# A change to a kernel

A Trainium2 kernel in Tile. Each change is traced through the code before it is run; then its result is given, and at the end why.

## The inputs

From the reference program:

~~~python
D_MODEL = 2048
BATCH = 1
SEQ = 256
DEPTH = 1
DEC_BATCH = 8
DEC_SEQ = 8
PAST_LEN = 2048
PAGE_SIZE = 128
MIX_WIDTH = D_MODEL
LRU_WIDTH = MIX_WIDTH // 2
LRU_BLOCKS = 8
LRU_BLOCK = LRU_WIDTH // LRU_BLOCKS
CONV_WIDTH = 4
LRU_C = 8.0
RWKV_WIDTH = MIX_WIDTH - LRU_WIDTH
RWKV_HEAD = 64
RWKV_HEADS = RWKV_WIDTH // RWKV_HEAD
DECAY_LORA = 64
A_LORA = 64
G_LORA = 160
SHIFT_WIDTH = 3 * RWKV_WIDTH + DECAY_LORA + A_LORA + G_LORA
P_TOTAL = 2 * LRU_WIDTH + SHIFT_WIDTH
RWKV_SPLITS = [RWKV_WIDTH, 2 * RWKV_WIDTH, 3 * RWKV_WIDTH,
               3 * RWKV_WIDTH + DECAY_LORA, 3 * RWKV_WIDTH + DECAY_LORA + A_LORA]
DECAY_SCALE = math.exp(-0.5)
N_MEM = 256
X_HEADS = 4
X_HEAD_DIM = D_MODEL // X_HEADS
D_FF = 4 * D_MODEL
LN_EPS = 1e-5
GN_EPS = 64e-5
ALPHA = (2 * DEPTH) ** 0.25
BETA = (8 * DEPTH) ** -0.25
kernel_name = "hymba_rglru_rwkv7_memxattn_step"
~~~

The reference program's inputs, by name, type and shape:

~~~text
x_prompt: float32 [1, 256, 2048]
x_sample: float32 [8, 8, 2048]
mem_prompt: float32 [1, 256, 2048]
cache_mem_k: float32 [1, 8, 256, 4, 512]
cache_mem_v: float32 [1, 8, 256, 4, 512]
state_lru_h: float32 [1, 8, 1024]
state_lru_conv: float32 [1, 8, 3, 1024]
state_rwkv_S: float32 [1, 8, 16, 64, 64]
state_rwkv_shift: float32 [1, 8, 3360]
w_in: float32 [1, 2048, 5408]
lru_conv_w: float32 [1, 4, 1024]
lru_conv_b: float32 [1, 1024]
lru_wa: float32 [1, 8, 128, 128]
lru_ba: float32 [1, 1024]
lru_wx: float32 [1, 8, 128, 128]
lru_bx: float32 [1, 1024]
lru_L: float32 [1, 1024]
rwkv_mu: float32 [1, 3360]
rwkv_w0: float32 [1, 1024]
rwkv_w_up: float32 [1, 64, 1024]
rwkv_a0: float32 [1, 1024]
rwkv_a_up: float32 [1, 64, 1024]
rwkv_g_up: float32 [1, 160, 1024]
rwkv_k_k: float32 [1, 1024]
rwkv_k_a: float32 [1, 1024]
rwkv_r_k: float32 [1, 16, 64]
rwkv_ln_w: float32 [1, 1024]
rwkv_ln_b: float32 [1, 1024]
w_out: float32 [1, 2048, 2048]
ln1_g: float32 [1, 2048]
ln1_b: float32 [1, 2048]
xa_wq: float32 [1, 2048, 2048]
xa_wk: float32 [1, 2048, 2048]
xa_wv: float32 [1, 2048, 2048]
xa_wo: float32 [1, 2048, 2048]
ln2_g: float32 [1, 2048]
ln2_b: float32 [1, 2048]
mlp_w1: float32 [1, 2048, 8192]
mlp_w2: float32 [1, 8192, 2048]
ln3_g: float32 [1, 2048]
ln3_b: float32 [1, 2048]
~~~

## The kernel

This version passes the check below. Parts that the changes do not touch are left out, as marked.

~~~python
import math
from contextlib import ExitStack
import numpy as np
import concourse.bass as bass
import concourse.tile as tile
from concourse import mybir
F32 = mybir.dt.float32
F32R = mybir.dt.float32r
AF = mybir.ActivationFunctionType
ALU = mybir.AluOpType
AX = mybir.AxisListType
PSUM = bass.MemoryType.PSUM
DRAM = bass.MemoryType.DRAM
D = 2048
NTOK = 320
NP = 256
KT = 16
HD = 64
NPAIR = 8
ALPHA = 2.0 ** 0.25
DECAY = math.exp(-0.5)
LN_EPS = 1e-5
GN_EPS = 64e-5
XSCALE = 512 ** -0.5
LRU_C = 8.0
T_CODE = [24, 25, 26]
WIN_TILES = []
# ... lines 28 to 30 left out
def _groups(n, first):
    g, m = [], 0
    while m < n:
        s = first if m == 0 else 1
        g.append((m, s))
        m += s
    return g
G_IN = _groups(len(WIN_TILES), 4)
G_SQ = _groups(16, 4)
G_V = [(0, 4), (4, 4), (8, 4), (12, 4)]
G_WO = [(0, 4), (4, 2)] + [(m, 1) for m in range(6, 16)]
C_ID, C_BO, C_ONE, C_ML, C_MU = 0, 128, 256, 384, 384 + 320
C_BM = C_MU + 256
C_MB = C_BM + 8
C_N = C_MB + 64
def _const_block():
# ... lines 47 to 49 left out
    c[:, C_BO:C_BO + 128] = (p[:, None] // 64 == p[None, :] // 64)
    c[:, C_ONE:C_ONE + 128] = 1.0
    t = np.arange(64)
    low = (t[:, None] > t[None, :]).astype(np.float32)
    same = (t[:, None] // 8 == t[None, :] // 8).astype(np.float32)
    up, upi = low.T, low.T + np.eye(64, dtype=np.float32)
    ml = np.stack([low] * 4 + [low * same], 1)
    mu = np.stack([np.stack([up, upi], 1), np.stack([up * same, upi * same], 1)], 1)
    c[:, C_ML:C_ML + 320] = np.tile(ml.reshape(64, 320), (2, 1))
    c[:, C_MU:C_MU + 256] = np.tile(mu.reshape(64, 256), (2, 1))
    c[:, C_BM:C_BM + 8] = (p[:, None] % 64 // 8 == np.arange(8)[None, :])
    off = (t[:, None] // 32 == t[None, :] // 32) & (t[:, None] // 16 > t[None, :] // 16)
    c[:, C_MB:C_MB + 64] = np.tile(off, (2, 1))
    return c
VEC = {}
_n = 0
for _name, _w in (("mu", 27), ("w0", 8), ("a0", 8), ("kk", 8), ("ka", 8), ("rk", 8), ("lnw", 8), ("lnb", 8),
                  ("cw0", 8), ("cw1", 8), ("cw2", 8), ("cw3", 8), ("cb", 8), ("ba", 8), ("bx", 8), ("lam", 8),
                  ("g1", 16), ("b1", 16), ("g2", 16), ("b2", 16), ("g3", 16), ("b3", 16),
                  ("h0", 64), ("sh", 216), ("cv", 192)):
    VEC[_name] = _n
    _n += _w
NVEC = _n
DER = {}
_n = 0
for _name, _w in (("w0h", 8), ("a0h", 8), ("ka2", 8), ("ka1", 8), ("nba", 8), ("bxh", 8), ("sp8", 8), ("nsp8", 8),
                  ("t0", 8), ("t1", 8), ("t2", 8), ("t3", 8), ("eps", 1), ("geps", 1), ("mdec", 1), ("pdec", 1)):
    DER[_name] = _n
    _n += _w
NDER = _n
NTMP = 18
NPB = 3
MARGIN = 0.3
QUEUE = 0.7
KSTEP = 0.0
class Sched:
    def __init__(self):
        self.clock = 0.0
        self.free = {"V": 0.0, "A": 0.0, "G": 0.0}
        self.tasks = []
        self.cur = None
        self.poll = lambda: None
    def account(self, e, op, a, k):
        out = a[0] if a else k["out"]
        n = 1
        for d in out.shape[1:]:
            n *= d
        if e == "T":
            m = a[1].shape[-1]
            if a[1].dtype == F32R:
                c = max(n / 2400.0, 0.107)
            else:
                c = max(m / 128 * 0.214, 4 * n / 2400.0)
                c *= 0.3 if m <= 32 else 0.75 if m <= 64 else 1.0
            self.clock += c
            if self.cur is not None:
                self.cur.t = max(self.cur.t, self.clock + 0.2)
            return
        if e == "V":
            c = 0.06 + 5.5e-3 * n if op == "reciprocal" else 0.12 + 1.06e-3 * n
        elif e == "A":
            c = 0.22 + 0.75e-3 * n
        else:
            c = 0.15 + 2.1e-3 * n
        t = self.clock if self.cur is None else max(self.clock, self.cur.t)
        end = max(self.free[e], t) + c
        self.free[e] = end
        if self.cur is not None:
            self.cur.t = end + 0.1
    def dma(self, t=2.5):
        if self.cur is not None:
            self.cur.t = max(self.clock, self.cur.t) + t
    def add(self, gen, name=None, after=0.0, eng=None):
        self.tasks.append(Task(gen, name, self.clock + after, eng is None, eng))
    def run(self, gen, name=None):
        task = Task(gen, name, self.clock)
        self.tasks.append(task)
        self.step(task)
    def alive(self, name):
        return any(t.name == name for t in self.tasks)
    def step(self, task):
        prev, self.cur = self.cur, task
        task.t = max(task.t, self.clock)
        try:
            x = next(task.gen)
            task.pe = x == PE
            task.eng = x if x in self.free else None
            if isinstance(x, float):
                task.t = max(task.t, self.clock) + x
        except StopIteration:
            self.tasks.remove(task)
        self.cur = prev
    def tick(self, budget=2.0):
        c0 = self.clock
        self.poll()
        moved = True
        while moved:
            moved = False
            for task in list(self.tasks):
                if task not in self.tasks:
                    continue
                if task.pe:
                    ok = task.t + MARGIN <= self.clock and self.clock - c0 <= budget
                else:
                    ok = task.t <= self.clock + 0.1
                    if task.eng:
                        ok = ok and self.free[task.eng] <= self.clock + QUEUE
                if ok:
                    self.step(task)
                    moved = True
    def drain(self, upto=None):
        while self.tasks and (upto is None or self.alive(upto)):
            t = min(self.tasks, key=lambda t: t.t)
            if t.pe:
                self.clock = max(self.clock, t.t)
            self.step(t)
class Task:
    def __init__(self, gen, name, t, pe=True, eng=None):
        self.gen, self.name, self.t, self.pe, self.eng = gen, name, t, pe, eng
PE = "PE"
class Eng:
    def __init__(self, eng, e, sch):
        self._x = (eng, e, sch)
    def __getattr__(self, op):
        eng, e, sch = self._x
        f = getattr(eng, op)
        def call(*a, **k):
            r = f(*a, **k)
            sch.account(e, op, a, k)
            return r
        return call
class Stream:
    def __init__(self, nc, sch, A, V, G, raw, hp, lp, srcs, ahead_load, ahead_conv):
        self.nc, self.sch, self.A, self.V, self.G = nc, sch, A, V, G
        self.raw, self.hp, self.lp = raw, hp, lp
        self.srcs = srcs
        self.al, self.ac = ahead_load, ahead_conv
        self.n_load = self.n_conv = 0
        self.r, self.c = {}, {}
        self.on_pool = lambda k: False
        self.pend = []
        sch.poll = self.poll
    def poll(self, upto=None):
        while self.pend:
            k, t, h, l, when = self.pend[0]
            if when > self.sch.clock and (upto is None or k > upto):
                return
            self.pend.pop(0)
            cur, self.sch.cur = self.sch.cur, None
            if self.on_pool(k):
                self.G.tensor_tensor(l, t, h.bitcast(F32), op=ALU.subtract)
            else:
                self.V.tensor_sub(l, t, h.bitcast(F32))
            self.sch.cur = cur
    def load(self):
        k = self.n_load
        t = self.raw.tile([128, 1024], F32, name="wraw")
        self.nc.sync.dma_start(t, self.srcs[k])
        self.r[k] = t
        self.n_load += 1
    def conv(self):
        k = self.n_conv
        t = self.r.pop(k)
        h = self.hp.tile([128, 1024], F32R, name="wh")
        l = self.lp.tile([128, 1024], F32R, name="wl")
        cur, self.sch.cur = self.sch.cur, None
        self.A.copy(h, t)
        self.sch.cur = cur
        self.pend.append((k, t, h, l, self.sch.free["A"]))
        self.c[k] = (h, l)
        self.n_conv += 1
    def get(self, i):
        while self.n_load < min(len(self.srcs), i + 1 + self.al):
            self.load()
        while self.n_conv < min(self.n_load, i + 1 + min(i, self.ac)):
            self.conv()
        self.poll(i)
        return self.c.pop(i)
def body(ctx, tc, I, O):
    nc = tc.nc
    ctx.enter_context(tc.manual_schedule())
    sch = Sched()
    V, A, G, T = (Eng(e, n, sch) for e, n in ((nc.vector, "V"), (nc.scalar, "A"), (nc.gpsimd, "G"), (nc.tensor, "T")))
    mult, add, sub, mx = ALU.mult, ALU.add, ALU.subtract, ALU.max
    cst = ctx.enter_context(tc.tile_pool(name="cst", bufs=1))
    up = ctx.enter_context(tc.tile_pool(name="units", bufs=1))
    rawp = ctx.enter_context(tc.tile_pool(name="wraw", bufs=4))
    hp = ctx.enter_context(tc.tile_pool(name="wh", bufs=3))
    lp = ctx.enter_context(tc.tile_pool(name="wl", bufs=3))
    psp = ctx.enter_context(tc.tile_pool(name="ps", bufs=8, space=PSUM))
    drp = ctx.enter_context(tc.tile_pool(name="dr", bufs=1, space=DRAM))
    def ax():
        return psp.tile([128, 512], F32, name="ps")
    K = cst.tile([128, C_N], F32, name="K")
    W = cst.tile([128, NVEC], F32, name="W")
    E = cst.tile([128, NDER], F32, name="E")
# ... lines 246 to 248 left out
    ML = K[:, C_ML:C_ML + 320].rearrange("p (c s) -> p c s", c=5)
    MU = K[:, C_MU:C_MU + 256].rearrange("p (c a t) -> p c a t", c=2, a=2)
    BM = K[:, C_BM:C_BM + 8]
    MB = K[:, C_MB:C_MB + 64]
    def vec(name, i, w=1):
        return W[:, VEC[name] + i:VEC[name] + i + w]
    def der(name, i=0, w=1):
        return E[:, DER[name] + i:DER[name] + i + w]
    sh_out = cst.tile([128, 27, 9], F32, name="sh_out")
    cv_out = cst.tile([128, 8, 9, 3], F32, name="cv_out")
    h_out = cst.tile([128, 8, 9], F32, name="h_out")
    srcs = []
    base = {}
    def reg(key, name, i0, n):
        base[key] = len(srcs)
        srcs.extend(I[name][i0 + i] for i in range(n))
    reg("w_in", "w_in", 0, 2 * len(WIN_TILES))
    reg("wk", "wk", 0, 32)
    reg("wv", "wv", 0, 24)
# ... lines 268 to 276 left out
    def mm_piece(i, p, g, act, N, ps, after=None):
# ... lines 278 to 292 left out
    def mm_group(first, g, act, N, after=None):
        ps = [ax() for _ in range(g)]
        for p in range(2 * g):
            mm_piece(first + p, p, g, act, N, ps, after)
        return ps
    def linear(name, groups, act, N, epilogue, last=None):
        pos = base[name]
        for m0, g in groups:
            ps = mm_group(pos, g, act, N, last if (m0, g) == groups[-1] else None)
            pos += 2 * g
            for i in range(g):
                epilogue(m0 + i, ps[i])
    def unit(i, n=NTOK, dt=F32R):
        return up.tile([128, 4, n], dt, tag=f"u{i}", name=f"u{i}")
    class Act:
        def __init__(self, units, n=NTOK, prod=None):
            self.H = [None] * 4
            self.L = [None] * 4
            self.units, self.n, self.prod = units, n, prod
            self.made = 0
            self.ahead = 2
        def need(self, kt):
            if self.prod is not None:
                while self.made <= min(kt, KT - 1):
                    self.prod(self.made)
                    self.made += 1
        def _get(self, kt):
            q = kt // 4
            if self.H[q] is None:
                self.H[q] = self.units[2 * q](self.n)
                self.L[q] = self.units[2 * q + 1](self.n)
            return q, kt % 4
        def h(self, kt):
            q, r = self._get(kt)
            return self.H[q][:, r, :]
        def l(self, kt):
            q, r = self._get(kt)
            return self.L[q][:, r, :]
        def __call__(self, kt):
            return self.h(kt), self.l(kt)
        def put(self, kt, raw, pool=False):
            h, l = self(kt)
            A.copy(h, raw)
            if pool:
                G.tensor_tensor(l, raw, h.bitcast(F32), op=sub)
            else:
                V.tensor_sub(l, raw, h.bitcast(F32))
    U = [lambda n, i=i: unit(i, n) for i in range(12)]
    Yraw = [unit(8 + i, dt=F32) for i in range(4)]
    def yt(m):
        return Yraw[m // 4][:, m % 4, :]
    def derive():
# ... lines 345 to 370 left out
        V.tensor_mul(t2, t2, t0)
        V.tensor_scalar(t3, lam, -1.0, 0.0, op0=mult, op1=mx)
        V.scalar_tensor_tensor(t3, t2, 2.0, t3, op0=mult, op1=add)
        V.tensor_scalar(der("sp8", 0, 8), t3, LRU_C, None, op0=mult)
        V.tensor_scalar(der("nsp8", 0, 8), t3, -LRU_C, None, op0=mult)
    mk = drp.tile([16, 128, NP], F32, name="mk")
    mv = drp.tile([128, 2, D], F32, name="mv")
    with ExitStack() as mx_ctx:
        tp = mx_ctx.enter_context(tc.tile_pool(name="tmp", bufs=NTMP))
        pp = mx_ctx.enter_context(tc.tile_pool(name="pair", bufs=NPB))
        p2 = mx_ctx.enter_context(tc.tile_pool(name="pair2", bufs=2))
        p1 = mx_ctx.enter_context(tc.tile_pool(name="one", bufs=1))
        def tmp(n=NTOK):
            return tp.tile([128, 352], F32, name="t")[:, :n]
        xr = {}
        def x_tile(kt):
            xr[kt] = t = tmp()
            nc.sync.dma_start(t, I["x"][kt // 2][:, kt % 2, :])
            if kt % 2 and st.n_load < 4:
                st.load()
            if kt == 7:
                nc.sync.dma_start(W, I["vecs"])
                nc.sync.dma_start(K, I["cst"])
        def x_prod(kt):
            while len(xr) < min(kt + 4, KT):
                x_tile(len(xr))
            X.put(kt, xr[kt], pool=kt % 2 == 1)
            if kt == 12:
                sch.add(derive(), "der", 1.0)
        X = Act(U[0:8], prod=x_prod)
        x_tile(0)
        st.load()
        code = p1.tile([128, NTOK], F32, name="code")
        sg = p1.tile([128, 2, NTOK], F32, name="sg")
        d1 = p1.tile([128, NTOK], F32, name="d1")
        nc.gpsimd.memset(d1, 0.0)
        MS = 64 * 16 + 16
        bm = [drp.tile([45 * MS], F32, name=f"bm{i}") for i in range(2)]
        bx = [drp.tile([45 * MS], F32, name=f"bx{i}") for i in range(2)]
        for i in range(2):
            nc.gpsimd.dma_start(bx[i][0:40960].rearrange("(p n) -> p n", p=128), d1)
            nc.gpsimd.dma_start(bx[i][40960:40960 + 5760].rearrange("(p n) -> p n", p=128), d1[:, :45])
        def blocks(t, h):
            return bass.AP(tensor=t.tensor, offset=t.offset + 4 * h * MS, ap=[[64, 64], [8 * MS, 5], [1, 64]])
        def diag(t):
            return bass.AP(tensor=t.tensor, offset=t.offset, ap=[[MS, 40], [64, 16], [1, 16]])
# ... lines 417 to 433 left out
        def codes(i, ps):
            z = tmp()
            yield from shifted(24 + i, ps, z)
            yield
            if i == 0:
                A.activation(code[0:64], z[0:64], AF.Tanh)
                A.copy(code[64:128], z[64:128])
            else:
                o = sg[:, i - 1, :]
                A.activation(o, z, AF.Tanh, scale=0.5)
                yield
                V.tensor_scalar(o, o, 0.5, 0.5, op0=mult, op1=add)
        def starts(ap):
            return [ap[:, 0:NP].rearrange("p (c t) -> p c t", t=64)[:, :, 0],
                    ap[:, NP:NTOK].rearrange("p (b t) -> p b t", t=8)[:, :, 0]]
        def c5(ap):
            return ap.rearrange("p (c t) -> p c t", t=64)
        HS = (slice(0, 64), slice(64, 128))
        LW = {}
        def loras(p):
            LW[p] = p2.tile([128, 128], F32, name="lw")
            nc.sync.dma_start(LW[p], I["lora"][p, :, 0])
        def mm(o, a, b, start=True, stop=True):
            T.matmul(o, a, b, start=start, stop=stop, skip_group_check=True)
        def rwkv(p, zr, zk, zv):
            while sch.alive("codes"):
                yield 0.5
            lw = LW.pop(p)
# ... lines 462 to 485 left out
            kk = k2
            V.tensor_scalar(kk, pn[:, :NTOK], 1e-24, None, op0=mx)
            yield PE
            pb = ax()
# ... lines 490 to 492 left out
            bv = pp.tile([128, NTOK], F32, name="bv")
# ... lines 494 to 501 left out
            AR = pp.tile([128, 5, 2, 64], F32, name="AR")
            BK = p1.tile([128, 5, 2, 64], F32, name="BK")
# ... lines 504 to 513 left out
            M1 = pp.tile([128, 5, 64], F32, name="M1")
# ... lines 515 to 518 left out
            PT = pp.tile([128, 12], F32, name="PT")
# ... lines 520 to 527 left out
            BT = pp.tile([128, 4, 2, 64], F32, name="BT")
# ... lines 529 to 535 left out
            VT = pp.tile([128, 4, 64], F32, name="VT")
# ... lines 537 to 543 left out
            N1 = pp.tile([128, 4, 64], F32, name="N1")
# ... lines 545 to 552 left out
            MN = pp.tile([128, 4, 2, 64], F32, name="MN")
# ... lines 554 to 557 left out
            G4 = pp.tile([128, 2, 2, 64], F32, name="G4")
            B4 = pp.tile([128, 2, 64], F32, name="B4")
            UV = pp.tile([128, 2, 64], F32, name="UV")
            p4 = []
            for i, h in enumerate(HS):
                p4.append(ax())
                mm(p4[i][:, 0:128], BK[h, 4, :, :], AR[h, 4, :, :])
                mm(p4[i][:, 128:192], BK[h, 4, :, :], ident[h, h])
                mm(p4[i][64:128, 192:256], zv[h, 256:320], ident[h, h])
            yield
            for i in range(2):
                V.tensor_mul(G4[:, i], p4[i][:, 0:128].rearrange("p (a t) -> p a t", a=2), MU[:, 1])
                A.copy(B4[:, i], p4[i][:, 128:192])
                A.copy(UV[64:128, i], p4[i][64:128, 192:256])
            while sch.alive(("rwkv", p - 2)):
                yield 1.0
            lg = p2.tile([128, 2, 128], F32, name="lg")
            nc.sync.dma_start(lg, I["lora"][p, :, 1:3])
            S0 = p2.tile([128, 8, 64], F32, name="S0")
            nc.sync.dma_start(S0, I["S0"][p])
            while "XT" not in inv:
                yield 1.0
            XT = inv["XT"]
# ... lines 581 to 584 left out
            S = None
            for c in range(4):
                pr = ax()
                for h in HS:
                    if c:
                        mm(pr[h, 0:64], AR[h, c, 0, :], S[h, :], True, False)
                    mm(pr[h, 0:64], MN[h, c, 0, :], VT[h, c, :], not c, True)
                R = p2.tile([128, 64], F32, name="R")
                V.tensor_copy(R, pr[:, 0:64])
                if c:
                    ts_ = p2.tile([128, 64], F32, name="ts")
                    G.tensor_scalar(ts_, S, PT[:, c:c + 1], None, op0=mult)
                yield PE
                for h in HS:
                    mm(pr[h, 64:128], XT[h, c, :], R[h, :])
                Uc = p2.tile([128, 64], F32, name="U")
                V.tensor_copy(Uc, pr[:, 64:128])
                yield PE
                for h in HS:
                    mm(pr[h, 128:192], BT[h, c, 0, :], Uc[h, :], True, False)
                    mm(pr[h, 128:192], BT[h, c, 1, :], VT[h, c, :], False, True)
                Sn = p2.tile([128, 64], F32, name="S")
                if c:
                    V.scalar_tensor_tensor(Sn, pr[:, 128:192], PT[:, c:c + 1], ts_, op0=mult, op1=add)
                else:
                    V.tensor_scalar(Sn, pr[:, 128:192], PT[:, 0:1], None, op0=mult)
                for h in HS:
                    q = po[h, c * 64:c * 64 + 64]
# ... lines 613 to 616 left out
                S = Sn
                yield PE
            nc.gpsimd.dma_start(O["Sp"][p], S)
            o = tmp()
            A.copy(o[:, :NP], po[:, :NP])
            while "po" not in smp:
                yield 1.0
            A.copy(o[:, NP:NTOK], smp["po"][:, 0:64])
# ... lines 625 to 648 left out
        def invert(p, M1, res):
            b = p % 2
            yield
            for h in range(2):
                nc.sync.dma_start(blocks(bm[b], h), M1[HS[h]])
            sch.dma()
            Mp = p1.tile([40, 16, 16], F32, name="Mp")
            Xp = p1.tile([40, 16, 16], F32, name="Xp")
            tt = p1.tile([40, 64], F32, name="tt")
            yield
            nc.sync.dma_start(Mp, diag(bm[b]))
            sch.dma()
            Mb = p1.tile([128, 5, 64], F32, name="Mb")
            nc.gpsimd.tensor_tensor(Mb, M1, MB[:, None, :].to_broadcast([128, 5, 64]), op=mult)
            nc.gpsimd.memset(Xp, 0.0)
            nc.gpsimd.memset(Xp.rearrange("p t s -> p (t s)")[:, 0:256:17], 1.0)
            yield
            for j in range(15):
# ... lines 667 to 671 left out
                if j % 5 == 4:
                    yield
            nc.sync.dma_start(diag(bx[b]), Xp)
            sch.dma()
            yield
            Xn = p1.tile([128, 5, 64], F32, name="Xn")
            for h in range(2):
                nc.sync.dma_start(Xn[HS[h]], blocks(bx[b], h))
            sch.dma()
            XT = p2.tile([128, 5, 64], F32, name="XT")
# ... lines 682 to 684 left out
            Q = [slice(32 * g, 32 * g + 32) for g in range(4)]
# ... lines 686 to 690 left out
            Z = p1.tile([128, 5, 32], F32, name="Z")
# ... lines 692 to 709 left out
            Z = p1.tile([128, 5, 32], F32, name="Z")
# ... lines 711 to 722 left out
        def sample(p, S0, AR, XT, G4, B4, UV, PT, res):
            lo = HS[1]
            RO = p1.tile([128, 2, 2, 64], F32, name="RO")
            ro = []
            for i, h in enumerate(HS):
                ro.append(ax())
                for b in range(8):
                    mm(ro[i][lo, b * 16:b * 16 + 16], S0[h, b, :], AR[h, 4, :, b * 8:b * 8 + 8])
# ... lines 731 to 734 left out
            yield PE
            pr = ax()
            for i, h in enumerate(HS):
                mm(pr[h, 0:64], RO[lo, i, 0, :], ident[lo, lo], True, False)
                mm(pr[h, 0:64], G4[lo, i, 0, :], UV[lo, i, :], False, True)
            R = p1.tile([128, 64], F32, name="R4")
            V.tensor_copy(R, pr[:, 0:64])
            yield PE
            for i, h in enumerate(HS):
# ... lines 744 to 747 left out
            um = [p1.tile([128, 8, 64], F32, name=f"um{i}") for i in range(2)]
# ... lines 749 to 767 left out
            G.tensor_tensor(S0, S0, PT[:, 4:12].unsqueeze(2).to_broadcast([128, 8, 64]), op=mult)
            nc.gpsimd.dma_start(O["Ss"][p], S0)
        lru = {}
        def lru_load(i):
            if i < 8:
                lru["w", i] = p2.tile([128, 2, 128], F32, name="lruw")
                nc.sync.dma_start(lru["w", i], I["lru_w"][i])
        def lru_task(i, ue):
            lw = lru.pop(("w", i))
# ... lines 777 to 785 left out
            V.scalar_tensor_tensor(xc[:, NP:NTOK].rearrange("p (b t) -> p b t", t=8), us[:, :, 3:11], vec("cw3", i),
                                   cx[:, 259:347].rearrange("p (b t) -> p b t", t=11)[:, :, 0:8], op0=mult, op1=add)
            nc.gpsimd.tensor_copy(cv_out[:, i, 0, :], ue[:, 256:259])
            nc.gpsimd.tensor_copy(cv_out[:, i, 1:9, :], us[:, :, 8:11])
            yield PE
            pa, px = ax(), ax()
# ... lines 792 to 815 left out
            t8 = p1.tile([128, 8], F32, name="t8")
# ... lines 817 to 821 left out
            V.tensor_tensor_scan(h, a, r, 0.0, op0=mult, op1=add)
            nc.gpsimd.tensor_copy(h_out[:, i, 0:1], h[:, 255:256])
            nc.gpsimd.tensor_copy(h_out[:, i, 1:9], h[:, NP:NTOK].rearrange("p (b t) -> p b t", t=8)[:, :, 7])
            while ("u", i) not in lru:
                yield 1.0
            u = lru.pop(("u", i))
# ... lines 828 to 839 left out
        def on_win(m, ps):
# ... lines 841 to 855 left out
            elif kind == "x":
# ... lines 857 to 863 left out
                sch.add(lru_task(i, ue), ("lru", i), 1.0)
            else:
                u = tmp()
                A.copy(u, ps[:, :NTOK])
# ... lines 868 to 870 left out
        def mem_prod(kt):
            t = tmp(NP)
            nc.sync.dma_start(t, I["mem"][kt // 4][:, kt % 4, :])
            Mm.put(kt, t, pool=kt % 2 == 1)
        Mm = Act(U[0:8], NP, prod=mem_prod)
        linear("w_in", G_IN, X, NTOK, on_win, lambda kt: Mm.need(kt) if kt % 4 == 3 and kt < 15 else None)
        st.on_pool = lambda k: False
        def on_k(m, ps):
            t = tmp(NP)
            A.copy(t, ps[:, :NP])
            nc.gpsimd.dma_start(mk[m], t)
            nc.gpsimd.dma_start(O["mem_k"][m], t)
        linear("wk", G_SQ, Mm, NP, on_k)
        sch.drain()
        nc.gpsimd.dma_start(O["shift"], sh_out)
        nc.gpsimd.dma_start(O["conv"], cv_out)
        nc.gpsimd.dma_start(O["lru_h"], h_out)
    def v_group(g, first, pool):
        ps = [ax() for _ in range(2)]
        for p in range(8):
            h, l = st.get(first + p)
            for j in range(2):
                kt = 2 * p + j
                wh, wl = h[:, j * 512:j * 512 + 512], l[:, j * 512:j * 512 + 512]
                for m in range(2):
                    sch.tick()
                    s = slice(m * 128, m * 128 + 128)
                    T.matmul(ps[m], Mm.h(kt)[:, s], wh, start=(kt == 0), stop=False)
                    T.matmul(ps[m], Mm.h(kt)[:, s], wl, start=False, stop=False)
                    T.matmul(ps[m], Mm.l(kt)[:, s], wh, start=False, stop=(kt == KT - 1))
        for m in range(2):
            t = pool.tile([128, 512], F32, name="av", bufs=1)
            A.copy(t, ps[m])
            nc.gpsimd.dma_start(mv[:, m, g * 512:g * 512 + 512], t)
            nc.gpsimd.dma_start(O["mem_v"][:, m, g * 512:g * 512 + 512], t)
    class Norm:
        def __init__(self, pool, gname, bname, dt):
            self.d = dt
            self.s1 = pool.tile([128, NTOK], F32, name="s1", bufs=1)
            self.s2 = pool.tile([128, NTOK], F32, name="s2", bufs=1)
            self.cb = pool.tile([128, NTOK], F32, name="cb", bufs=1)
            self.pool, self.gn, self.bn = pool, gname, bname
        def at(self, m):
            return self.d[m // 4][:, m % 4, :]
        def seen(self, m):
# ... lines 916 to 931 left out
            else:
                q = self.pool.tile([128, NTOK], F32, name="sq", bufs=2)
                A.activation(q, d, AF.Square)
                if m < KT - 1:
                    G.tensor_tensor(self.s1, self.s1, d, op=add)
                    G.tensor_tensor(self.s2, self.s2, q, op=add)
                else:
                    T.matmul(self.p1, ones, d, start=False, stop=True)
                    T.matmul(self.p2, ones, q, start=False, stop=True)
                    A.activation(der("t0"), der("eps"), AF.Sqrt)
        def add(self, m):
            sch.run(self.seen(m), self.gn if m < KT - 1 else None)
        def finish(self):
            rs = self.s2
            A.activation(self.cb, self.p1, AF.Square, scale=1.0 / D)
            V.scalar_tensor_tensor(rs, self.p2, 1.0 / D, self.cb, op0=mult, op1=sub)
            A.activation(self.s1, self.p1, AF.Copy, scale=1.0 / D)
            A.activation(rs, rs, AF.Sqrt, bias=der("eps"))
            V.reciprocal(rs, rs)
        def out(self, m, pool=False):
            d = self.at(m)
            e = G if pool else V
            e.tensor_tensor(d, d, self.s1, op=sub)
            e.tensor_tensor(d, d, self.s2, op=mult)
            A.activation(d, d, AF.Identity, scale=vec(self.gn, m), bias=vec(self.bn, m))
            return d
    def normed(nm, Xa, name):
        Xa.prod = lambda m: sch.drain((name, m))
        def make(m):
            d = nm.at(m)
            V.tensor_sub(d, d, nm.s1)
            V.tensor_mul(d, d, nm.s2)
            yield "A"
            A.activation(d, d, AF.Identity, scale=vec(nm.gn, m), bias=vec(nm.bn, m))
            A.copy(Xa.h(m), d)
            yield "G"
            G.tensor_tensor(Xa.l(m), d, Xa.h(m).bitcast(F32), op=sub)
        for m in range(KT):
            sch.add(make(m), (name, m), sch.free["V"] - sch.clock, "V")
    def dtiles():
        return [unit(8 + i, dt=F32) for i in range(4)]
    rp = ctx.enter_context(tc.tile_pool(name="runits", bufs=1, reuse_waits="tile"))
    RU = [lambda n, i=i: rp.tile([128, 4, n], F32R, tag=f"r{i}", name=f"r{i}") for i in range(8)]
    with ExitStack() as c:
        wp = c.enter_context(tc.tile_pool(name="n1", bufs=2, reuse_waits="tile"))
        sp = c.enter_context(tc.tile_pool(name="soft", bufs=1, reuse_waits="tile"))
        cp = c.enter_context(tc.tile_pool(name="cache", bufs=4, reuse_waits="tile"))
        Y = Act(RU, prod=lambda kt: Y.put(kt, yt(kt), pool=kt % 2 == 1))
        def ahead(act):
            for kt in range(KT):
                act.need(kt)
                sch.cur.t = min(sch.free["A"], sch.free["V"])
                yield
        sch.add(ahead(Y))
        for g in range(3):
            v_group(g, base["wv"] + 8 * g, sp)
        n1 = Norm(wp, "g1", "b1", dtiles())
        xres = {}
        def on_out(m, ps):
            for k in range(m, min(m + 2, KT)):
                if k not in xres:
                    xres[k] = wp.tile([128, NTOK], F32, name="rs")
                    nc.gpsimd.dma_start(xres[k], I["x"][k // 2][:, k % 2, :])
            V.scalar_tensor_tensor(n1.at(m), xres[m], ALPHA, ps[:, :NTOK], op0=mult, op1=add)
            n1.add(m)
        linear("w_out", G_SQ, Y, NTOK, on_out)
        n1.finish()
        X1 = Act(RU)
        normed(n1, X1, "x1")
        v_group(3, base["wv3"], sp)
        At = Act(U[0:8])
        At.ahead = 0
        def softmax(ps, pr):
            mxt = sp.tile([128, 8], F32, name="mx")
            sv = ps.rearrange("p (g m) -> p g m", g=2)
            V.tensor_reduce(mxt[:, 0:2], sv, axis=AX.X, op=ALU.max)
            V.tensor_scalar(mxt[:, 2:4], mxt[:, 0:2], -XSCALE, None, op0=mult)
            sch.cur.t += 0.6
            yield
            for g in range(2):
                A.activation(pr[:, g, :], sv[:, g, :], AF.Exp, scale=XSCALE, bias=mxt[:, 2 + g:3 + g],
                             accum_out=mxt[:, 4 + g:5 + g])
            yield
            V.reciprocal(mxt[:, 6:8], mxt[:, 4:6])
            for g in range(2):
                V.tensor_scalar(pr[:, g, :], pr[:, g, :], mxt[:, 6 + g:7 + g], None, op0=mult)
        def attend_prompt(h, q):
            kt_ = ring["k"][9 * h]
            ps = ax()
            for t in range(2):
                for k in range(4):
                    mm(ps[:, t * 256:t * 256 + 256], q[k][:, t * 128:t * 128 + 128], kt_[:, k, :], k == 0, k == 3)
                if t == 0:
                    yield PE
            load_k()
            yield
            while sch.alive(("attp", h - 1)):
                yield 0.5
            vt_ = ring["v"][9 * h]
            pr = sp.tile([128, 2, 256], F32, name="pr")
            yield from softmax(ps, pr)
            yield PE
            pt = ax()
            for t in range(2):
                for m in range(2):
                    T.transpose(pt[:, m * 256 + t * 128:m * 256 + t * 128 + 128], pr[:, t, m * 128:m * 128 + 128],
                                ident)
            yield
            prT = sp.tile([128, 2, 256], F32, name="prT")
            A.copy(prT, pt.rearrange("p (m t) -> p m t", m=2))
            yield PE
            for d2 in range(2):
                pa = ax()
                for dd in range(2):
                    dt_ = 2 * d2 + dd
                    for m in range(2):
                        mm(pa[:, dd * 256:dd * 256 + 256], vt_[:, m, dt_ * 128:dt_ * 128 + 128], prT[:, m, :],
                           m == 0, m == 1)
                for dd in range(2):
                    kk_ = 4 * h + 2 * d2 + dd
                    o = pa[:, dd * 256:dd * 256 + 256]
                    A.copy(At.h(kk_)[:, :NP], o)
                    V.tensor_sub(At.l(kk_)[:, :NP], o, At.h(kk_)[:, :NP].bitcast(F32))
                sch.cur.t = sch.clock
                if d2:
                    load_v()
                yield PE
        def attend_sample(h, q):
            ps = ax()
            for g2 in range(2):
                for g in range(4):
                    kc = ring["k"][9 * h + 1 + 4 * g2 + g]
                    for k in range(4):
                        mm(ps[g * 32:g * 32 + 32, g2 * 256:g2 * 256 + 256],
                           q[k][:, NP + 32 * g2:NP + 32 * g2 + 32], kc[:, k, :], k == 0, k == 3)
                    load_k()
                    yield KSTEP
                    yield PE
            while sch.alive(("atts", h - 1)):
                yield 0.5
            pr = sp.tile([128, 2, 256], F32, name="prs")
            yield from softmax(ps, pr)
            yield PE
            pt = ax()
            for g2 in range(2):
                for m in range(2):
                    T.transpose(pt[:, (g2 * 2 + m) * 128:(g2 * 2 + m) * 128 + 128], pr[:, g2, m * 128:m * 128 + 128],
                                ident)
            yield
            prT = sp.tile([128, 2, 256], F32, name="prTs")
            A.copy(prT, pt.rearrange("p (m t) -> p m t", m=2))
            yield PE
            for g2 in range(2):
                pa = ax()
                for g in range(4):
                    vc = ring["v"][9 * h + 1 + 4 * g2 + g]
                    for m in range(2):
                        mm(pa[g * 32:g * 32 + 32, :], prT[:, g2, m * 128 + g * 32:m * 128 + g * 32 + 32],
                           vc[:, m, :], m == 0, m == 1)
                    load_v()
                    yield KSTEP
                    yield PE
                av = sp.tile([128, 512], F32, name="av", bufs=1)
                A.copy(av, pa)
                yield PE
                pt = ax()
                for k in range(4):
                    T.transpose(pt[:, k * 128:k * 128 + 128], av[:, k * 128:k * 128 + 128], ident)
                yield
                v = pt.rearrange("p (k x) -> p k x", k=4)
                c0 = NP + 32 * g2
                for g in range(4):
                    hh = At.H[h][:, :, c0 + 8 * g:c0 + 8 * g + 8]
                    A.copy(hh, v[:, :, 40 * g:40 * g + 8])
                    V.tensor_sub(At.L[h][:, :, c0 + 8 * g:c0 + 8 * g + 8], v[:, :, 40 * g:40 * g + 8],
                                 hh.bitcast(F32))
                yield PE
        qs = {}
        ring = {"k": [], "v": []}
        order = [(h, b) for h in range(4) for b in range(-1, 8)]
        def load_k():
            if len(ring["k"]) < len(order):
                h, b = order[len(ring["k"])]
                t = cp.tile([128, 4, 256], F32, name="kc")
                nc.gpsimd.dma_start(t, mk[4 * h:4 * h + 4].rearrange("k p m -> p k m") if b < 0 else I["cache_k"][h, b])
                ring["k"].append(t)
        def load_v():
            if len(ring["v"]) < len(order):
                h, b = order[len(ring["v"])]
                t = cp.tile([128, 2, 512], F32, name="vc")
                nc.gpsimd.dma_start(t, mv[:, :, h * 512:h * 512 + 512] if b < 0 else I["cache_v"][h, b])
                ring["v"].append(t)
        for _ in range(4):
            load_k()
            load_v()
        def on_q(m, ps):
            h = m // 4
            q = sp.tile([128, NTOK], F32, name="q", bufs=6)
            qs.setdefault(h, []).append(q)
            A.copy(q, ps[:, :NTOK])
            if m % 4 == 3:
                At.h(4 * h)
                q = qs.pop(h)
                sch.add(attend_prompt(h, q), ("attp", h), 3.0)
                sch.add(attend_sample(h, q), ("atts", h), 4.0)
        linear("wq", G_SQ, X1, NTOK, on_q)
        def at_need(kt):
            if kt == 12:
                sch.drain()
        At.prod = at_need
        def residual(nm, pool, Xa, m, ps):
            t = pool.tile([128, NTOK], F32, name="rs")
            V.scalar_tensor_tensor(t, Xa.h(m).bitcast(F32), ALPHA, ps, op0=mult, op1=add)
            V.scalar_tensor_tensor(nm.at(m), Xa.l(m).bitcast(F32), ALPHA, t, op0=mult, op1=add)
            nm.add(m)
        n2 = Norm(wp, "g2", "b2", dtiles())
        def on_wo(m, ps):
            residual(n2, wp, X1, m, ps[:, :NTOK])
        ps = [ax() for _ in range(6)]
        for i0, n in ((0, 6), (8, 3), (6, 2), (11, 1)):
            m0, g = G_WO[i0 // 8]
            for p in range(n):
                mm_piece(base["wo", i0] + p, i0 % 8 + p, g, At, NTOK, ps[m0:m0 + g])
        for m in range(6):
            on_wo(m, ps[m])
        base["wo"] = base["wo", 12]
        linear("wo", G_WO[2:], At, NTOK, on_wo)
        n2.finish()
        X2 = Act(RU)
        normed(n2, X2, "x2")
    with ExitStack() as c:
        hb = c.enter_context(tc.tile_pool(name="hid", bufs=1, reuse_waits="tile"))
        wp = c.enter_context(tc.tile_pool(name="n3", bufs=2, reuse_waits="tile"))
        HU = [lambda n, i=i: hb.tile([128, 4, n], F32R, name=f"h{i}") for i in range(8)]
        n3 = None
        for ch in range(4):
            H = Act(U[0:8] if ch % 2 == 0 else HU)
            def hidden(m, ps):
                r = wp.tile([128, NTOK], F32, name="r1", bufs=4)
                A.activation(r, ps[:, :NTOK], AF.Relu)
                yield "G"
                G.tensor_tensor(r, r, r, op=mult)
                yield "A"
                A.copy(H.h(m), r)
                yield "V"
                V.tensor_sub(H.l(m), r, H.h(m).bitcast(F32))
            def on_1(m, ps):
                sch.run(hidden(m, ps), ("h", m))
            H.prod = lambda kt: sch.drain(("h", kt))
            H.ahead = 0
            def on_2(m, ps):
                a = n3.at(m)
                p = ps[:, :NTOK]
                if ch == 0:
                    t = wp.tile([128, NTOK], F32, name="rs")
                    V.scalar_tensor_tensor(t, X2.h(m).bitcast(F32), ALPHA, p, op0=mult, op1=add)
                    V.scalar_tensor_tensor(a, X2.l(m).bitcast(F32), ALPHA, t, op0=mult, op1=add)
                else:
                    V.tensor_add(a, a, p)
                if ch == 3:
                    n3.add(m)
# ... lines 1193 to 1197 left out
        for m in range(KT):
            nc.sync.dma_start(O["y"][m], n3.out(m, pool=m % 8 in (1, 4, 6)))
def _pieces(w, groups):
    out = []
    for m0, g in groups:
        s = w[:, m0 * 128:(m0 + g) * 128].reshape(2 * g, 8 // g, 128, g * 128)
        out.append(s.transpose(0, 2, 1, 3).reshape(2 * g, 128, 1024))
    return np.concatenate(out, 0)
def _cols(v):
    return np.ascontiguousarray(v.reshape(-1, 128).T)
def _layout(a):
# ... lines 1209 to 1218 left out
    tiles = {"x": 0, "g": 1024, "r": base, "k": base + 1024, "v": base + 2048}
    cols = [codes[:, i * 128:i * 128 + 128] if k == "c" else w[:, tiles[k] + i * 128:tiles[k] + i * 128 + 128]
            for k, i in WIN_TILES]
    r["w_in"] = _pieces(np.concatenate(cols, 1), G_IN)
# ... lines 1223 to 1239 left out
    ck = a["cache_mem_k"][0].reshape(8, 256, 4, 4, 128)
    r["cache_k"] = ck.transpose(2, 0, 4, 3, 1)
    cv = a["cache_mem_v"][0].reshape(8, 2, 128, 4, 512)
    r["cache_v"] = cv.transpose(3, 0, 2, 1, 4)
    mu = np.zeros((27 * 128,), f)
    mu[:3360] = a["rwkv_mu"][0]
# ... lines 1246 to 1248 left out
    def put(name, x):
        v[:, VEC[name]:VEC[name] + x.shape[1]] = x
    put("mu", _cols(mu))
    for n, s in (("w0", "rwkv_w0"), ("a0", "rwkv_a0"), ("kk", "rwkv_k_k"), ("ka", "rwkv_k_a"), ("lnw", "rwkv_ln_w"),
                 ("lnb", "rwkv_ln_b"), ("cb", "lru_conv_b"), ("ba", "lru_ba"), ("bx", "lru_bx"), ("lam", "lru_L"),
                 ("g1", "ln1_g"), ("b1", "ln1_b"), ("g2", "ln2_g"), ("b2", "ln2_b"), ("g3", "ln3_g"),
                 ("b3", "ln3_b")):
        put(n, _cols(a[s][0]))
# ... lines 1257 to 1265 left out
_OUTS = {"y": (16, 128, NTOK), "mem_k": (16, 128, NP), "mem_v": (128, 2, D), "lru_h": (128, 8, 9),
         "conv": (128, 8, 9, 3), "Sp": (8, 128, 64), "Ss": (8, 128, 8, 64), "shift": (128, 27, 9)}
def _unlayout(o):
    y = o["y"].reshape(D, NTOK).T
    yp = y[:NP].reshape(1, NP, D)
    ys = y[NP:].reshape(8, 8, D)
    mk = o["mem_k"].reshape(D, NP).T.reshape(1, 1, NP, 4, 512)
    mv = o["mem_v"].transpose(1, 0, 2).reshape(1, 1, NP, 4, 512)
    h = o["lru_h"].transpose(2, 1, 0).reshape(9, 1024)
    cv = o["conv"].transpose(2, 3, 1, 0).reshape(9, 3, 1024)
    Sp = o["Sp"].reshape(16, 64, 64).transpose(0, 2, 1).reshape(1, 1, 16, 64, 64)
    Ss = o["Ss"].reshape(16, 64, 8, 64).transpose(2, 0, 3, 1).reshape(1, 8, 16, 64, 64)
    sh = o["shift"].transpose(2, 1, 0).reshape(9, 27 * 128)[:, :3360]
    out = (yp, ys, mk, mv, h[None, :1], cv[None, :1], Sp, sh[None, :1], h[None, 1:], cv[None, 1:], Ss, sh[None, 1:])
    return tuple(np.ascontiguousarray(x, dtype=np.float32) for x in out)
def kernel(**inputs):
    import concourse.bacc as _bacc
    from concourse.bass_utils import run_bass_kernel_spmd as _run
    arrays = _layout({k: np.asarray(v) for k, v in inputs.items()})
    nc = _bacc.Bacc("TRN2", target_bir_lowering=False, num_devices=1)
    I = {k: nc.dram_tensor("in_" + k, x.shape, mybir.dt.from_np(x.dtype), kind="ExternalInput").ap()
         for k, x in arrays.items()}
    O = {k: nc.dram_tensor("out_" + k, s, F32, kind="ExternalOutput").ap() for k, s in _OUTS.items()}
    with tile.TileContext(nc) as tc, ExitStack() as ctx:
        body(ctx, tc, I, O)
    r = _run(nc, [{"in_" + k: x for k, x in arrays.items()}], core_ids=[0])
    return _unlayout({k: r.results[0]["out_" + k] for k in _OUTS})
~~~

## The check

Each version is built for the chip and then run in the instruction-level simulator with its race detector on. The run must end, and the outputs must be finite and agree with the reference within bounds. A version can fail by a data race, a semaphore race, a deadlock, NaN or inf, wrong values, a read of memory that it has not written, or a refusal by the build. The simulator fills memory that was never written with NaN and refuses most reads of bytes that still belong to an earlier tile. Tile gives a tile its slot at its first write; tiles of one tag take their slots in the order in which the code first writes them, while other ready work may be reordered; a deadlock over slots is found when the kernel is built.

## Change 1, to the kernel above

~~~diff
--- before.py
+++ after.py
@@ -81,7 +81,7 @@
 NPB = 3
 MARGIN = 0.3
 QUEUE = 0.7
-KSTEP = 0.0
+NKV = 8
 class Sched:
     def __init__(self):
         self.clock = 0.0
@@ -975,7 +975,7 @@
     with ExitStack() as c:
         wp = c.enter_context(tc.tile_pool(name="n1", bufs=2, reuse_waits="tile"))
         sp = c.enter_context(tc.tile_pool(name="soft", bufs=1, reuse_waits="tile"))
-        cp = c.enter_context(tc.tile_pool(name="cache", bufs=4, reuse_waits="tile"))
+        cp = c.enter_context(tc.tile_pool(name="cache", bufs=NKV, reuse_waits="tile"))
         Y = Act(RU, prod=lambda kt: Y.put(kt, yt(kt), pool=kt % 2 == 1))
         def ahead(act):
             for kt in range(KT):
@@ -1016,18 +1016,18 @@
             for g in range(2):
                 V.tensor_scalar(pr[:, g, :], pr[:, g, :], mxt[:, 6 + g:7 + g], None, op0=mult)
         def attend_prompt(h, q):
-            kt_ = ring["k"][9 * h]
+            kt_ = ring[18 * h]
             ps = ax()
             for t in range(2):
                 for k in range(4):
                     mm(ps[:, t * 256:t * 256 + 256], q[k][:, t * 128:t * 128 + 128], kt_[:, k, :], k == 0, k == 3)
                 if t == 0:
                     yield PE
-            load_k()
+            release(h, 0)
             yield
             while sch.alive(("attp", h - 1)):
                 yield 0.5
-            vt_ = ring["v"][9 * h]
+            vt_ = ring[18 * h + 9]
             pr = sp.tile([128, 2, 256], F32, name="pr")
             yield from softmax(ps, pr)
             yield PE
@@ -1054,19 +1054,18 @@
                     V.tensor_sub(At.l(kk_)[:, :NP], o, At.h(kk_)[:, :NP].bitcast(F32))
                 sch.cur.t = sch.clock
                 if d2:
-                    load_v()
+                    release(h, 1)
                 yield PE
         def attend_sample(h, q):
             ps = ax()
             for g2 in range(2):
-                for g in range(4):
-                    kc = ring["k"][9 * h + 1 + 4 * g2 + g]
-                    for k in range(4):
+                kc = ring[18 * h + 1 + 4 * g2:]
+                for k in range(4):
+                    for g in range(4):
                         mm(ps[g * 32:g * 32 + 32, g2 * 256:g2 * 256 + 256],
-                           q[k][:, NP + 32 * g2:NP + 32 * g2 + 32], kc[:, k, :], k == 0, k == 3)
-                    load_k()
-                    yield KSTEP
-                    yield PE
+                           q[k][:, NP + 32 * g2:NP + 32 * g2 + 32], kc[g][:, k, :], k == 0, k == 3)
+                release(h, 0, 4 * g2, 4 * g2 + 3)
+                yield PE
             while sch.alive(("atts", h - 1)):
                 yield 0.5
             pr = sp.tile([128, 2, 256], F32, name="prs")
@@ -1083,14 +1082,12 @@
             yield PE
             for g2 in range(2):
                 pa = ax()
-                for g in range(4):
-                    vc = ring["v"][9 * h + 1 + 4 * g2 + g]
-                    for m in range(2):
+                vc = ring[18 * h + 10 + 4 * g2:]
+                for m in range(2):
+                    for g in range(4):
                         mm(pa[g * 32:g * 32 + 32, :], prT[:, g2, m * 128 + g * 32:m * 128 + g * 32 + 32],
-                           vc[:, m, :], m == 0, m == 1)
-                    load_v()
-                    yield KSTEP
-                    yield PE
+                           vc[g][:, m, :], m == 0, m == 1)
+                release(h, 1, 4 * g2, 4 * g2 + 3)
                 av = sp.tile([128, 512], F32, name="av", bufs=1)
                 A.copy(av, pa)
                 yield PE
@@ -1107,23 +1104,22 @@
                                  hh.bitcast(F32))
                 yield PE
         qs = {}
-        ring = {"k": [], "v": []}
-        order = [(h, b) for h in range(4) for b in range(-1, 8)]
-        def load_k():
-            if len(ring["k"]) < len(order):
-                h, b = order[len(ring["k"])]
-                t = cp.tile([128, 4, 256], F32, name="kc")
-                nc.gpsimd.dma_start(t, mk[4 * h:4 * h + 4].rearrange("k p m -> p k m") if b < 0 else I["cache_k"][h, b])
-                ring["k"].append(t)
-        def load_v():
-            if len(ring["v"]) < len(order):
-                h, b = order[len(ring["v"])]
-                t = cp.tile([128, 2, 512], F32, name="vc")
-                nc.gpsimd.dma_start(t, mv[:, :, h * 512:h * 512 + 512] if b < 0 else I["cache_v"][h, b])
-                ring["v"].append(t)
-        for _ in range(4):
-            load_k()
-            load_v()
+        ring, spent = [], set()
+        order = [(h, w, b) for h in range(4) for w in "kv" for b in range(-1, 8)]
+        def release(h=-1, w=0, b0=-1, b1=-1):
+            spent.update(range(18 * h + 9 * w + 1 + b0, 18 * h + 9 * w + 2 + b1))
+            while len(ring) < len(order) and (len(ring) < NKV or len(ring) - NKV in spent):
+                h, w, b = order[len(ring)]
+                t = cp.tile([128, 1024], F32, name="kv")
+                if w == "k":
+                    src = mk[4 * h:4 * h + 4].rearrange("k p m -> p k m") if b < 0 else I["cache_k"][h, b]
+                    t = t.rearrange("p (k m) -> p k m", k=4)
+                else:
+                    src = mv[:, :, h * 512:h * 512 + 512] if b < 0 else I["cache_v"][h, b]
+                    t = t.rearrange("p (m d) -> p m d", m=2)
+                nc.sync.dma_start(t, src)
+                ring.append(t)
+        release()
         def on_q(m, ps):
             h = m // 4
             q = sp.tile([128, NTOK], F32, name="q", bufs=6)
~~~

### Trace

1. The diff, hunk by hunk.
   - Constants: `KSTEP` goes, `NKV = 8` comes.
   - Pool `cache`: `bufs=4` becomes `bufs=NKV`.
   - `attend_prompt`: `ring["k"][9 * h]` becomes `ring[18 * h]`, `ring["v"][9 * h]` becomes `ring[18 * h + 9]`; `load_k()` and `load_v()` become `release(h, 0)` and `release(h, 1)`.
   - `attend_sample`, scores: loop order is now k outer, g inner, over four column tiles of one PSUM bank, with one release per `g2`.
   - `attend_sample`, values: m outer, g inner, one release per `g2`; the per-g yields go.
   - Loader: one list of 72 tiles under tag `kv`, shape [128, 1024], loaded on `nc.sync` instead of `nc.gpsimd`, gated by `spent`.

2. Space. Before, tags `kc` and `vc` held 4 slots each of 4096 bytes per partition: 32768 bytes. Now one tag holds 8 x 4096 = 32768. There is no growth.

3. Index arithmetic. `order` gives K of head h at 18h (prompt) and 18h+1..18h+8, V at 18h+9 and 18h+10..18h+17. `release(h, 0)` spends `range(18h, 18h+1)`. `release(h, 0, 4, 7)` spends 18h+5..18h+8. `release(h, 1, 0, 3)` spends 18h+10..18h+13. The bare `release()` adds only -18, which is never tested. The rebinding of `h` and `w` in the loop comes after `spent.update`. All indices match the reads.

4. Shapes and names. `t.rearrange("p (k m) -> p k m", k=4)` gives [128, 4, 256], as `cache_k` after `transpose(2, 0, 4, 3, 1)` and the rearranged `mk` slice do. The V view is [128, 2, 512], as `cache_v` and `mv` give. The two printed uses of `KSTEP` are both removed.

5. Can a tile be reused before its readers are issued? Tile n is written only when n-8 is in `spent`, and each `release` stands after the matmuls that read those tiles. Tiles are first written in list order. Tile 8 is listed after the second batch of prompt score matmuls, once tile 0 is spent; in the same way tile 40 follows tile 32; tile 71 follows tile 63. Tile orders the DMA behind the readers of the tile whose slot it takes, so no overwrite arises.

6. The gate raises another question: can a task index `ring` past its end? No line waits for a tile to be listed, so the order of the generator steps decides. Head 0 starts with tiles 0..7.
   - `attend_prompt` is added at c+3.0 and is earlier in `tasks` than `attend_sample` at c+4.0. Its first step costs 4 x 0.427 = 1.7, from at least c+3.3 to c+5.0.
   - `attend_sample` then meets 4.0 + 0.3 <= 5.0, with 1.7 of budget 2.0 used. It reads tiles 1..4, all present, costs 16 x 0.128 = 2.05, and spends 1..4. Tile 0 is not spent, so nothing loads.
   - The next tick steps the prompt first: `release(0, 0)` spends 0 and loads 8..12. The sample's second half needs 5..8, now present; it spends 5..8 and loads up to 16.
   - The prompt's third step reads `ring[9]`, present.

7. Tile 17 needs tile 9 spent, which happens at the prompt's `d2 == 1`. The sample's second value half reads 14..17. The prompt leads at every stage: softmax, transposes, then two value steps near c+18 to c+21. The sample has its first value half, the `av` copy, four transposes and eight small copies and subtractions before its second half, near c+28. Tile 17 is listed by then. The first value half needs 10..13, listed since the second score half.

8. Across heads: `attend_prompt(1)` opens with `ring[18]`, which needs tile 10 spent; `attend_sample(1)` needs tiles 19..22, and 22 needs 14 spent, the last value half of head 0. Head 0 reaches it near c+30, having used about 18 of task time. Between `on_q` calls for m=3 and m=7 lie four projections; at three products for each kt, as `v_group` has them, each costs 48 x 0.133 = 6.4. The second add thus comes near c+43 and its sample starts after c+47. The margin is wide if `mm_piece`, whose lines are left out, ticks regularly. Heads 2 and 3 repeat this.

9. The final `sch.drain()` picks the least `t`. For head 3 fresh in the list: prompt step 1, then sample step 1 (its `t` is c+4), then prompt step 2, then sample step 2. Tile 62 needs 54 spent, and prompt step 2 has done that. The same order holds as under ticks.

10. Interleaved PSUM groups. For k=0, each g writes partitions 32g..32g+31 with start set; k=1..3 accumulate. The Trainium skill's PSUM page says a first matmul clears bits over the bank times the 32-partition quadrants written, and that groups in different quadrants are independent. M is 32 here, so each g owns one quadrant. The start for `g2`=1 clears bits over the finished half only, not data. The value loop does the same over 512 columns. Each operand keeps K=128, so these are column tiles, not differing row tiles. No sum is lost.

11. The move to `nc.sync`. `mk` and `mv` were written by gpsimd DMAs. The DMA page of the Trainium skill says a queue does not order dependent DMAs, only a completion semaphore does; both are Tile DRAM tiles, so the read carries a tracked dependency whatever the queue. `v_group(3)` writes the last `mv` columns before `release()` is first called.

12. Can the sync queue lock up, with weight loads behind a cache load waiting for its slot? That load waits on matmuls emitted earlier in the program, whose own weight and cache loads stand earlier on the same queue. Every wait points backwards, so there is no cycle; only stalls are possible.

13. The q tiles have `bufs=6`: m=6 reuses the first q of head 0. Its last read is the second sample score half, near c+11, while m=6 comes well after c+20. The `pr`, `prT`, `av` and `At` accesses keep their order, and the `alive` waits remain.

14. Weighing. The riskiest new accesses are `ring[18 * h + 1 + 4 * g2:]` and `ring[18 * h]`, which rely on task timing; step order and the distance between heads make the tiles present, and `len(ring) - NKV in spent` closes reuse. What remains is the tick spacing in unseen lines. The forecast is a pass.

Verdict before the run: it passes the check (chance of passing: 86 in 100).

### Result

The version deadlocked.

~~~text
DeadlockException: Deadlock detected!
Tile mx_10333 (needed by I-10334, InstTensorReduce from kernel.py::177) is waiting for a slot of tag 'mx' (without tag= or offset=, a tile's tag is its name) of pool 'soft' (bufs=1); all of that tag's slots are held by mx_10323.
Tile kv_10420 (needed by I-10421, InstDMACopy from kernel.py::1120) is waiting for a slot of tag 'kv' (without tag= or offset=, a tile's tag is its name) of pool 'cache' (bufs=8); all of that tag's slots are held by kv_10290, kv_10292, kv_10294, kv_10296, kv_10314, kv_10316, kv_10318, kv_10320.
If the tiles on a line above must be live at the same time, raise bufs= for their tag or give some of them another tag.
  line 1285, in kernel: with tile.TileContext(nc) as tc, ExitStack() as ctx:
~~~

## Trying a fix

The message has `mx_10333`, wanted by the `V.tensor_reduce` I-10334, waiting for the single `mx` slot held by `mx_10323`. Both come from `softmax`, which writes `mxt`, yields before `Exp` and again before `V.reciprocal`. The `alive` waits order prompt against prompt and sample against sample, never the two kinds. The change cut the sample's eight score steps to two, so both tasks now reach `softmax` together. The second reduction is queued ahead of the first task's reciprocal and scalings, which must run to free the slot; with emission order kept on VectorE, this is a cycle. The eight named `kv` tiles fit 9 to 16 of a head; `kv_10420` then fits tile 17, waiting for prompt value matmuls behind that softmax: a consequence. Prompt and sample need separate statistics slots, as `pr` and `prs` already have. Separate names supply this without undoing the grouped steps.

~~~diff
--- before.py
+++ after.py
@@ -1002,6 +1002,6 @@
         At = Act(U[0:8])
         At.ahead = 0
-        def softmax(ps, pr):
-            mxt = sp.tile([128, 8], F32, name="mx")
+        def softmax(ps, pr, name):
+            mxt = sp.tile([128, 8], F32, name=name)
             sv = ps.rearrange("p (g m) -> p g m", g=2)
             V.tensor_reduce(mxt[:, 0:2], sv, axis=AX.X, op=ALU.max)
@@ -1030,5 +1030,5 @@
             vt_ = ring[18 * h + 9]
             pr = sp.tile([128, 2, 256], F32, name="pr")
-            yield from softmax(ps, pr)
+            yield from softmax(ps, pr, "mx")
             yield PE
             pt = ax()
@@ -1070,5 +1070,5 @@
                 yield 0.5
             pr = sp.tile([128, 2, 256], F32, name="prs")
-            yield from softmax(ps, pr)
+            yield from softmax(ps, pr, "mxs")
             yield PE
             pt = ax()
~~~

At most one prompt and one sample softmax are open, since each kind waits for its predecessor, so one slot under each name closes the cycle. The new tag adds 32 bytes of data per partition, before padding. The host schedule does not change, so ring indices stay as they built. PSUM is tight at six `wo` tiles plus one per task, exactly eight. A second hidden wait or a fault seen only in simulation remains possible, but a pass is likely. Chance of passing: 87 in 100.

The patched version passed the check.

The patched version passed in the simulator, with both softmaxes under separate tags; it was not run on a chip. That bears out the shared `mx` slot as the cause, and the `kv` wait as its consequence. Only the sample's tag is new; the prompt keeps `mx`. The patch cures the fault for the check, and keeps the grouped steps and their overlap. It gives up only the space of one small slot per partition.

## Why change 1 failed

The rule that decides the case is that a tag with one slot keeps it until the last access to its tile, so with emission order kept on an engine, a write that needs the slot must not stand ahead of the accesses on that engine that free it. The message shows the slot still held, and `bufs=1` in the code gives the tag only that one. The kernel before the change shared `mx` too: there, eight `yield KSTEP` / `yield PE` pairs held the sample back before its softmax, so timing alone protected these lines.

On a chip. The build stops while the instructions are being ordered, so no program exists and nothing reaches a chip.

The trace in hindsight. Step 13 lists "`pr`, `prT`, `av` and `At` accesses keep their order" and omits `mx`, the single-buffer tag that both attention tasks write. Step 7's "The prompt leads at every stage" checks who starts first, not whether the prompt has finished. Step 12's "Every wait points backwards" was argued for the loads and is false for the kernel: the second reduce waits on readers issued after it.

The trace's own model showed that an overlap was possible. After its second score half the sample may resume about 0.5 later (0.2 from `account`, 0.3 from `MARGIN`). The prompt's softmax starts near that point, adds `sch.cur.t += 0.6`, yields, issues two exponentials and yields again before its reciprocal. The sample's reduce can fall inside that window.

Step 6's load pattern, 8..12 then 13..16, agrees with the ids in the message. The runs do not refute steps 7 and 8 on the listing of tiles: the message already names a copy for `kv_10420`, so that tile was listed and only its slot was missing. Step 14's "What remains is the tick spacing in unseen lines" is false, since the shared `mx` slot remained as well.

To carry over. When a change alters the step timing of interleaved tasks, list every tag that more than one of them writes, and compare the tiles that can be open at once with its slots. With one slot, check that the first task's last read is issued before the second task's first write, not merely that the first task starts earlier.
